# A change to a kernel

A Trainium2 kernel in raw Bass. Each change is traced through the code before it is run; then its result is given, and at the end why.

## The inputs

From the reference program:

~~~python
D_MODEL = 1024
BATCH = 1
SEQ = 1024
DEPTH = 1
HGRN_HEADS = 4
HGRN_DK = 128
HGRN_DV = 128
HGRN_WIDTH = HGRN_HEADS * HGRN_DK
CHUNK = 64
ATTN_HEADS = 8
ATTN_KV_HEADS = 2
ATTN_GROUP = ATTN_HEADS // ATTN_KV_HEADS
ATTN_HD = 64
ATTN_WIDTH = ATTN_HEADS * ATTN_HD
KV_WIDTH = ATTN_KV_HEADS * ATTN_HD
WINDOW = 128
BLOCK = 128
MIX_WIDTH = HGRN_HEADS * HGRN_DV + ATTN_WIDTH
PROJ_WIDTH = 4 * HGRN_WIDTH + ATTN_WIDTH + 2 * KV_WIDTH
SPLITS = [HGRN_WIDTH, 2 * HGRN_WIDTH, 3 * HGRN_WIDTH, 4 * HGRN_WIDTH,
          4 * HGRN_WIDTH + ATTN_WIDTH, 4 * HGRN_WIDTH + ATTN_WIDTH + KV_WIDTH]
D_FF = -(-8 * D_MODEL // (3 * 256)) * 256
EPS = 1e-6
NEG_INF = -1e30
kernel_name = "hymba_hgrn2_swa_sink_block"
_drawn_inputs = setup_inputs
def setup_inputs(seed: int = 0) -> dict:
    key = jax.random.key(seed)
    ks = jax.random.split(key, 14)
    f32 = jnp.float32
    nrm = lambda k, shape, scale: jax.random.normal(k, shape, f32) * scale
    return {
        "x": jax.random.normal(ks[0], (BATCH, SEQ, D_MODEL), f32),
        "norm1_gain": 1.0 + nrm(ks[1], (DEPTH, D_MODEL), 0.02),
        "w_in": nrm(ks[2], (DEPTH, D_MODEL, PROJ_WIDTH), D_MODEL ** -0.5),
        "hgrn_lb_logits": nrm(ks[3], (DEPTH + 1, HGRN_WIDTH), 0.5),
        "hgrn_out_gain": 1.0 + nrm(ks[4], (DEPTH, HGRN_DV), 0.02),
        "q_norm_gain": 1.0 + nrm(ks[5], (DEPTH, ATTN_HD), 0.02),
        "k_norm_gain": 1.0 + nrm(ks[6], (DEPTH, ATTN_HD), 0.02),
        "attn_sinks": nrm(ks[7], (DEPTH, ATTN_HEADS), 0.5),
        "w_out": nrm(ks[8], (DEPTH, MIX_WIDTH, D_MODEL), MIX_WIDTH ** -0.5),
        "norm2_gain": 1.0 + nrm(ks[9], (DEPTH, D_MODEL), 0.02),
        "w_ffn_gate": nrm(ks[10], (DEPTH, D_MODEL, D_FF), D_MODEL ** -0.5),
        "w_ffn_up": nrm(ks[11], (DEPTH, D_MODEL, D_FF), D_MODEL ** -0.5),
        "w_ffn_down": nrm(ks[12], (DEPTH, D_FF, D_MODEL), D_FF ** -0.5),
    }
def setup_inputs(seed=0):
    import zlib
    import numpy as np
    out = dict(_drawn_inputs(seed))
    spreads = {}
    factors = {'norm1_gain': 4.031,
     'hgrn_out_gain': 6.507,
     'q_norm_gain': 8.0,
     'k_norm_gain': 8.0,
     'attn_sinks': 64.0,
     'norm2_gain': 12.306}
    for name, (base, spread) in spreads.items():
        noise = np.random.default_rng([zlib.crc32(name.encode()), seed]).standard_normal(out[name].shape)
        drawn = base * np.exp(spread * noise) if base else spread * noise
        out[name] = __import__('jax').numpy.asarray(drawn.astype(out[name].dtype))
    for name, factor in factors.items():
        out[name] = (out[name] * factor).astype(out[name].dtype)
    return out
~~~

## The kernel

This version passes the check below. Parts that the changes do not touch are left out, as marked.

~~~python
from contextlib import ExitStack
import concourse.bass as bass
from concourse import mybir
ALU = mybir.AluOpType
ACT = mybir.ActivationFunctionType
AX = mybir.AxisListType
F32 = mybir.dt.float32
F32R = mybir.dt.float32r
BF16 = mybir.dt.bfloat16
I8 = mybir.dt.int8
P = 128
D = 1024
T = 1024
KT = D // P
HALF = 512
NH = 4
NC = T // P
HD = 64
AH, KVH = 8, 2
GRP = AH // KVH
VW = (NH * P + KVH * HD) // 2
F = 2816
FT = F // P
EPS = 1e-6
TINY = 1e-18
NEG = -1e30
LEVELS = 7
KB = 1024
N_PROJ = 5 + 3 * NH
N_UNITS = N_PROJ + 9
V_FIRST = 5
LAG = 3
H0_EXTRA = 6
OC_EXTRA = 4
OUT_EARLY = 14
TAIL = 2
def schedule():
    def proj(tiles):
        return [("P", 2 * u + half, part) for u in tiles for half in range(2) for part in range(4)]
    def tile(hd, j):
        return 5 + 3 * hd + j
    def out(group):
        parts = (2, 2, 1)[group]
        return [("O", 16 * group + g, part) for g in range(16) for part in range(parts)]
    def weights_after(d):
        if d[0] == "P" and d[1] % 2 == 1 and d[2] == 3:
            return d[1] // 2 + 2
        if d[0] == "O" and d[1] < 32 and d[1] % 4 == 3 and d[2] == 1:
            return N_PROJ + d[1] // 4 + 2
        return N_UNITS
    def mix(dense, steps, lead=0):
        res, k, n = [], 0, len(dense) - lead
        for seen, d in enumerate(dense, 1):
            res.append(d)
            if weights_after(d) < N_UNITS:
                res.append(("W", weights_after(d)))
            while k < len(steps) and seen >= lead and k * n <= (seen - lead) * len(steps):
                res += steps[k]
                k += 1
        for s in steps[k:]:
            res += s
        return res
# ... lines 63 to 67 left out
    def take(n):
        taken[0] += n
        return dense[taken[0] - n:taken[0]]
    order = [("W", 0), ("W", 1)]
    order += [("V", n, t) for n in range(2) for t in range(NC) if (n, t) > (0, V_FIRST)]
    for u in range(5):
        order += mix(proj([u]), [[("AM", u - 1)], [("AN", u - 1)]] if u else [], lead=3)
        order += [("AS", u)]
    order += mix(take(4), [[("AM", 4)], [("AN", 4)]], lead=2)
    units = 2 * NC
    steps = []
    for i in range(units + LAG + 1):
        steps.append([s for s in (("PV", i - LAG - 1), ("TR", i - LAG), ("SN", i - 2), ("SC", i), ("SE", i - 1))
                      if 0 <= s[1] < units])
    order += mix(take(20), steps[:units + LAG], lead=1)
    order += [("H1", 0)]
    steps = [steps[units + LAG], [("HK", 0)], [("HQ", 0)], [("HS", 0)], [("H2", 0)], [("LV", 0, 0)],
             [("KT", 0), ("KE", 0)], [("LV", 0, 1)]]
    order += mix(take(8 + H0_EXTRA), steps)
    for h in range(NH):
        last = h == NH - 1
        steps = []
        for lv in range(LEVELS):
            steps.append([("LM", h, lv)] + ([("LV", h, lv + 2)] if lv + 2 < LEVELS else []))
        if h:
            steps[1] += [("OM", h - 1)]
            steps[2] += [("ON", h - 1)]
        if last:
            steps[3] += [("FD", 1), ("FD", 0), ("MS", 6)]
            order += mix(take(n_p + 32 - taken[0]), steps)
            order += [("FD", 2), ("FD", 3), ("F", 0)]
            steps = [[("OC", h, c)] for c in range(NC)] + [[("OS", h)], [("OM", h)], [("ON", h)], [("MS", 7)]]
            steps[2] += [("F", 1)]
            steps[5] += [("F", 2)]
            order += mix(take(len(dense) - taken[0]), steps)
        else:
            if h == NH - 2:
                for step in mix(take(n_p - taken[0]), steps[:6]):
                    order += [step]
                    if step[:2] == ("P", 2 * N_PROJ - 1):
                        order += [("MS", step[2])]
                order += mix(take(TAIL), steps[6:])
            else:
                order += mix(take(24 * (h + 2) - taken[0]), steps)
            order += [("H1", h + 1)]
            steps = [[("OC", h, c)] for c in range(NC)] + [[("OS", h)]]
            steps[0] += [("HK", h + 1)]
            steps[1] += [("HQ", h + 1)]
            steps[3] += [("HS", h + 1)]
            steps[4] += [("H2", h + 1)]
            steps[5] += [("LV", h + 1, 0)]
            steps[7] += [("KT", h + 1)]
            steps[8] += [("KE", h + 1), ("LV", h + 1, 1)]
            if h == NH - 2:
                steps[6] += [("MS", 4)]
                steps[8] += [("MS", 5)]
                order += mix(take(OUT_EARLY - TAIL), steps)
            else:
                order += mix(take(8 + OC_EXTRA), steps, lead=1)
    order += [("FD", 4), ("FD", 5)] + [("O", 32 + g, 0) for g in range(4)] + [("NL", 0)]
    for m in range(KT):
        order += ([("NL", m + 1)] if m < KT - 1 else []) + [("N2", m)]
        order += [("O", 36 + 2 * m + half, 0) for half in range(2) if m < KT - 2]
    order += [("F", 3), ("F", 4), ("F", 5)]
    return order
def build(nc, xT, wv, wproj, wo_a, wo_b, wo_c, wg, wu, wd, gain1, gain2, lbl, ogain, qgain, kgain, sinks, yT):
    ctx = ExitStack()
    with ctx:
        used = {}
        def at(name, kb, shape, dt=F32):
            return nc.alloc_sbuf_tensor_at(name, shape, dt, offset=16640 + int(kb * KB))
        def sem(name):
            return ctx.enter_context(nc.semaphore(name))
# ... lines 141 to 146 left out
        S = at("S", 5.5, [P, 2, P])
        small = at("small", 6.5, [P, 120])
        g1, g2 = small[:, 0:8], small[:, 8:16]
# ... lines 150 to 185 left out
        K = at("K", 147, [P, T])
        Q = at("Q", 151, [P, T])
        B = at("B", 155, [P, T])
        DD = [at("D0", 159, [P, T]), at("D1", 163, [P, T])]
        M = [at("M0", 167, [P, T]), at("M1", 171, [P, T])]
        A = at("A", 175, [P, T])
        X0 = at("X0", 179, [P, T])
        KDT = at("KDT", 183, [P, NC, P])
# ... lines 194 to 196 left out
        def qi(hh):
            return rec[:, hh + 1, :] if hh < NH - 1 else X0[:, :]
        def on_tmp(hh):
            return (X0, X0, rawf, M[0])[hh]
        u2hi = at("u2hi", 39, [P, KT, T], F32R)
        u2lo = at("u2lo", 91, [P, KT, T], F32R)
# ... lines 203 to 212 left out
        ps = ctx.enter_context(nc.psum_tensor("ps", [P, 8, HALF], F32))
# ... lines 214 to 237 left out
        s_lvs, s_lve, s_lvm, s_lmm, s_cp = sem("lv_sub"), sem("lv_exp"), sem("lv_mul"), sem("lv_product"), sem("lv_kept")
# ... lines 239 to 242 left out
        s_omm, s_oadd = sem("out_group"), sem("out_added")
        s_nsq, s_nacc, s_nss, s_nln, s_nrs = (sem("n2_square"), sem("n2_added"), sem("n2_sum"), sem("n2_ln"),
                                              sem("n2_rstd"))
        s_u2hi, s_u2lo = sem("u2_hi"), sem("u2_lo")
        s_fraw = [sem(f"fraw{p}_in") for p in range(6)]
        s_fhi, s_flo = sem("ffn_w_hi"), sem("ffn_w_lo")
        s_gsc, s_gr = sem("gate_scaled"), sem("silu_scaled")
        s_fmm, s_silu, s_hid, s_hhi, s_hlo = (sem("gate_up_group"), sem("gate_silu"), sem("hidden"),
                                              sem("hidden_hi"), sem("hidden_lo"))
        s_dmm, s_dadd = sem("down_group"), sem("down_added")
        s_out = sem("y_out")
        order = schedule()
        N_CONST = 6
        NVP = 4
        KV = KT // NVP
        VP = KV * VW
        def nk(i):
            return P if i < 2 else 2 * P
        def tr_count(i):
            return i + 1 if i < 2 else 2 * i
        def unit_used(u):
            return (s_pmm, 2 * (u + 1)) if u < N_PROJ else (s_omm, 4 * (u - N_PROJ + 1))
        def out_bank(g):
            return (2 * N_PROJ + g) % 3 if g < 32 else (0, 1, 2, 7)[g % 4]
        def down_bank(first, g):
            return ((3, 4, 5, 6), (0, 1, 2, 7))[g // 4 % 2][g % 4] if first else g % 8
        def ffn_bank(first, p, half):
            return ((3, 4), (5, 6), (0, 1), (2, 7))[p][half] if first else 2 * p + half
        block = ctx.enter_context(nc.Block())
        @block.sync
        def _(sp):
            xv = xT.rearrange("(k p) t -> k p t", p=P)
            sp.dma_start(g1, gain1).then_inc(s_g1, 16)
            for k in range(KT):
                sp.dma_start(x[:, k, :], xv[k, :, :]).then_inc(s_x[k], 16)
                if k < NVP:
                    sp.dma_start(vraw[:, k * VP:(k + 1) * VP], wv[0, :, k * VP:(k + 1) * VP]).then_inc(s_vraw[k], 16)
            for dst, src in ((g2, gain2), (lb_in, lbl), (og, ogain), (sink, sinks), (qg, qgain), (kg, kgain)):
                sp.dma_start(dst, src).then_inc(s_const, 16)
            for step in order:
# ... lines 283 to 305 left out
                if step[0] == "FD":
                    p = step[1]
                    sp.wait_ge(*((s_on, 3), (s_kq, 8), (s_lmm, 2 * LEVELS * NH), (s_lmm, 2 * LEVELS * NH), (s_oc, 32), (s_on, 4))[p])
                    sp.dma_start(fraw[p][:, :], (wg[0], wu[0], wg[1], wu[1], wd[0], wd[1])[p]).then_inc(s_fraw[p], 16)
            with sp.Fori(0, FT // 2 - 1) as i:
# ... lines 311 to 322 left out
        def _(pool):
            n0 = [0]
            def step0(ins):
                n0[0] += 1
                ins.then_inc(s_pool0, 1)
                pool.wait_ge(s_pool0, n0[0])
            step0(nc.gpsimd.memset(ones[:, :], 1.0))
            step0(nc.gpsimd.memset(eps, EPS))
# ... lines 331 to 333 left out
            for k in range(1, KT):
                pool.wait_ge(s_sq, k + 1)
                if k > 1:
                    pool.wait_ge(s_acc, k - 1)
                nc.gpsimd.tensor_tensor(sq[:, 0, :], sq[:, 0, :], sq[:, 1 + k % 3, :], ALU.add).then_inc(s_acc, 1)
            step0(nc.gpsimd.memset(blk[:, :], 0.0))
# ... lines 340 to 347 left out
            for lv in range(LEVELS):
                L = 1 << lv
# ... lines 350 to 361 left out
            for step in order:
                if step[0] == "H1":
                    hh = step[1]
                    if hh == 0:
                        pool.wait_ge(s_tr, tr_count(2 * NC - 1))
                        nc.gpsimd.memset(A[:, :], 0.0).then_inc(s_setup, 1)
                    pool.wait_ge(s_sig, 3 * hh + 3)
                    gv = rawg[hh % 2]
                    nc.gpsimd.tensor_tensor(gv[:, :], gv[:, :], DD[0][:, :], ALU.mult).then_inc(s_gm, 1)
                elif step[0] == "H2":
                    hh = step[1]
                    pool.wait_ge(s_eb, 2 * hh + 1)
                    pool.wait_ge(s_kq, 2 * hh + 2)
                    if hh == NH - 1:
                        pool.wait_ge(s_on, 2)
                    nc.gpsimd.tensor_tensor(qi(hh), Q[:, :], DD[0][:, :], ALU.mult).then_inc(s_qi, 1)
                elif step[0] == "LV":
                    _, hh, lv = step
                    L = 1 << lv
                    if lv == 0:
                        pool.wait_ge(s_qi, hh + 1)
                    elif lv == 1:
                        pool.wait_ge(s_kt, 2 * hh + 2)
                    elif lv == 2:
                        pool.wait_ge(s_lmm, 14 * hh + 2)
                    else:
                        pool.wait_ge(s_lvm, 2 * (7 * hh + lv - 1))
                    b4 = B[:, :].rearrange("p (b l) -> p b l", l=2 * L)
                    mid = b4[:, :, L - 1:L].broadcast_to([P, T // (2 * L), 2 * L])
                    nc.gpsimd.tensor_tensor(DD[lv % 2][:, :].rearrange("p (b l) -> p b l", l=2 * L), b4, mid,
                                            ALU.subtract).then_inc(s_lvs, 1)
            for m in range(1, KT):
                pool.wait_ge(s_nsq, m + 1)
                if m > 1:
                    pool.wait_ge(s_nacc, m - 1)
                nc.gpsimd.tensor_tensor(nacc[:, :], nacc[:, :], nsq[:, m % 2, :], ALU.add).then_inc(s_nacc, 1)
            pool.wait_ge(s_nrs, 1)
            with pool.Fori(0, FT // 2) as i:
                for j in range(2):
                    for half in range(2):
                        pool.wait_ge(s_silu, 4 * i + (2 * j + half + 1))
                        gv = gate[j][:, half, :]
                        nc.gpsimd.tensor_tensor(gv, gv, nrs[:, half * HALF:(half + 1) * HALF], ALU.mult)\
                            .then_inc(s_gr, 1)
        @block.scalar
        def _(act):
            nc.scalar.preload_act_table_set("natural_log_exp_and_others")
            act.wait_ge(s_g1, 16)
            for k in range(KT):
                act.wait_ge(s_x[k], 16)
                nc.scalar.activation(uhi[:, k, :], x[:, k, :], ACT.Copy, scale=g1[:, k:k + 1]).then_inc(s_uhi, 1)
                if k < NVP:
                    act.wait_ge(s_vraw[k], 16)
# ... lines 415 to 420 left out
            act.wait_ge(s_ss, 2)
            nc.scalar.activation(rs[:, :], ps[:, 6:8, :], ACT.Ln, scale=1.0 / D, bias=eps).then_inc(s_ln, 1)
            act.wait_ge(s_ln, 1)
            nc.scalar.activation(rs[:, :], rs[:, :], ACT.Exp, scale=-0.5).then_inc(s_rs, 1)
            for i in range(NVP):
                act.wait_ge(s_vraw[i], 32)
# ... lines 427 to 432 left out
            def value_out(g):
                n, t = g // NC, g % NC
                act.wait_ge(s_vmm, g + 1)
                nc.scalar.activation(v[:, t, n * VW:(n + 1) * VW], ps[:, g % 8, 0:VW], ACT.Copy,
                                     scale=rtok[:, t:t + 1]).then_inc(s_vev, 1)
            for g in range(V_FIRST + 1):
                value_out(g)
            for step in order:
                kind = step[0]
                if kind == "W":
# ... lines 443 to 446 left out
                    n = 6 * P if N_PROJ + 4 <= u < N_PROJ + 8 else 8 * P
                    nc.scalar.activation(whi[u % 2][:, 0:n], wraw[u % 2][:, 0:n], ACT.Copy).then_inc(s_whi, 1)
                    if u == 1:
                        act.wait_ge(s_lb, 2)
# ... lines 451 to 459 left out
                elif kind == "AN":
# ... lines 461 to 466 left out
                    act.wait_ge(s_aln, i + 1)
                    nc.scalar.activation(ars[:, :], ars[:, :], ACT.Exp, scale=-0.5).then_inc(s_ars, 1)
                elif kind == "SE":
                    i = step[1]
# ... lines 471 to 479 left out
                elif kind == "TR":
                    i = step[1]
                    if i >= 2:
                        act.wait_ge(s_tr, tr_count(i) - 1)
                        act.wait_ge(s_pv, i)
                        nc.scalar.activation(pT[:, 0, :], ps[:, 5, :], ACT.Copy).then_inc(s_pte0, 1)
                elif kind == "PV":
                    i = step[1]
# ... lines 488 to 493 left out
                elif kind == "H1":
# ... lines 495 to 498 left out
                    else:
                        act.wait_ge(s_lvm, 14 * hh)
                    nc.scalar.activation(rawf[:, :], rawf[:, :], ACT.Sigmoid).then_inc(s_sig, 1)
                    nc.scalar.activation(DD[1][:, :], rawq[:, :], ACT.Sigmoid).then_inc(s_sig, 1)
                    nc.scalar.activation(DD[0][:, :], rawg[hh % 2][:, :], ACT.Sigmoid).then_inc(s_sig, 1)
                    nc.scalar.preload_act_table_set("natural_log_exp_and_others")
                    act.wait_ge(s_sig, 3 * hh + 1)
                    nc.scalar.activation(B[:, :], rawf[:, :], ACT.Ln, scale=omlb[:, hh:hh + 1],
                                         bias=lb[:, hh:hh + 1]).then_inc(s_lnf, 1)
                elif kind == "H2":
                    hh = step[1]
                    act.wait_ge(s_scan, hh + 1)
                    act.wait_ge(s_gm, hh + 1)
                    nc.scalar.activation(DD[0][:, :], B[:, :], ACT.Exp).then_inc(s_eb, 1)
                    if hh >= 2:
                        act.wait_ge(s_st, NC * (hh - 1))
                    nc.scalar.activation(ebt[:, 8 * (hh % 2):8 * (hh % 2) + 8], B[:, P - 1:T:P], ACT.Exp)\
                        .then_inc(s_eb, 1)
                    act.wait_ge(s_d2, hh + 1)
                    nc.scalar.activation(DD[1][:, :], DD[1][:, :], ACT.Exp).then_inc(s_e2, 1)
                elif kind == "KE":
                    hh = step[1]
                    for x2 in range(2):
                        act.wait_ge(s_kt, 2 * hh + x2 + 1)
                        if hh and not x2:
                            act.wait_ge(s_oc, NC * hh)
                        nc.scalar.activation(KDT[:, 4 * x2:4 * x2 + 4, :], ps[:, 3 + x2, :], ACT.Copy)\
                            .then_inc(s_kte, 1)
                elif kind == "LV":
                    _, hh, lv = step
                    L = 1 << lv
                    act.wait_ge(s_lvs, 7 * hh + lv + 1)
                    if lv == 0:
                        act.wait_ge(*((s_lmm, 14 * hh) if hh else (s_tr, tr_count(2 * NC - 1))))
                        nc.scalar.activation(M[1][:, :], DD[0][:, :], ACT.Exp, scale=-1.0).then_inc(s_lve, 1)
                        act.wait_ge(s_lve, 14 * hh + 1)
                        nc.scalar.activation(DD[0][:, :], DD[0][:, :], ACT.Exp).then_inc(s_lve, 1)
                        continue
                    dv = DD[lv % 2][:, :].rearrange("p (b u l) -> p b u l", u=2, l=L)
                    nc.scalar.activation(dv[:, :, 0, :], dv[:, :, 0, :], ACT.Exp, scale=-1.0).then_inc(s_lve, 1)
                    nc.scalar.activation(dv[:, :, 1, :], dv[:, :, 1, :], ACT.Exp).then_inc(s_lve, 1)
                elif kind == "OC":
# ... lines 541 to 546 left out
                elif kind == "OS":
                    hh = step[1]
                    act.wait_ge(s_oev, 2 * hh + 2)
                    if hh:
                        act.wait_ge(*((s_on1, hh), (s_kq, 2 * NH - 1), (s_lmm, 2 * LEVELS * NH))[hh - 1])
                    nc.scalar.activation(on_tmp(hh)[:, :], rec[:, hh, :], ACT.Square).then_inc(s_osq, 1)
                elif kind == "ON":
                    hh = step[1]
                    act.wait_ge(s_oss, 2 * hh + 2)
                    nc.scalar.activation(on_tmp(hh)[:, :], ps[:, 5:7, :], ACT.Ln, scale=1.0 / P, bias=eps)\
                        .then_inc(s_oln, 1)
                    act.wait_ge(s_oln, hh + 1)
                    nc.scalar.activation(on_tmp(hh)[:, :], on_tmp(hh)[:, :], ACT.Exp, scale=-0.5).then_inc(s_ors, 1)
                elif kind == "MS":
                    i = step[1]
                    if i < 4:
                        act.wait_ge(*((s_ufree, i + 1) if i < 3 else (s_pmm, 2 * N_PROJ)))
                        dst, src = mhi0[:, i, :], att[:, i, :]
                    else:
                        act.wait_ge(s_on, i - 3)
                        act.wait_ge(s_mlo, 4)
                        src = rec[:, i - 4, :]
                        dst = mhi1[:, i - 4, :] if i < 7 else mhi3[:, :]
                    nc.scalar.activation(dst, src, ACT.Copy).then_inc(s_mhi, 1)
                elif kind == "NL":
                    m = step[1]
                    act.wait_ge(s_oadd, 32 + 2 * m + 2)
                    nc.scalar.activation(u2hi[:, m, :], h[:, m, :], ACT.Copy, scale=g2[:, m:m + 1])\
                        .then_inc(s_u2hi, 1)
                    if m >= 3:
                        act.wait_ge(s_nacc, m - 2)
                    dst = nsq[:, m % 2, :] if m else nacc[:, :]
                    nc.scalar.activation(dst, h[:, m, :], ACT.Square).then_inc(s_nsq, 1)
                elif kind == "F":
                    p = step[1]
                    act.wait_ge(s_fraw[p], 16)
                    act.wait_ge(*((s_on, 3), (s_lmm, 2 * LEVELS * NH), (s_lmm, 2 * LEVELS * NH), (s_oc, 32), (s_on, 4), (s_omm, 48))[p])
                    nc.scalar.activation(fhi[p][:, :], fraw[p][:, :], ACT.Copy).then_inc(s_fhi, 1)
            act.wait_ge(s_nss, 2)
            nc.scalar.activation(nrs[:, 0:HALF], ps[:, 2, :], ACT.Ln, scale=1.0 / D, bias=eps).then_inc(s_nln, 1)
            nc.scalar.activation(nrs[:, HALF:T], ps[:, 7, :], ACT.Ln, scale=1.0 / D, bias=eps).then_inc(s_nln, 1)
            act.wait_ge(s_nln, 2)
            nc.scalar.activation(nrs[:, :], nrs[:, :], ACT.Exp, scale=-0.5).then_inc(s_nrs, 1)
            def ffn(i, last):
                for j in range(2):
                    for half in range(2):
                        act.wait_ge(s_gsc, 4 * i + (2 * j + half + 1))
                        nc.scalar.activation(gate[j][:, half, :], gate[j][:, half, :], ACT.Silu).then_inc(s_silu, 1)
                    for half in range(2):
                        act.wait_ge(s_hid, 4 * i + (2 * j + half + 1))
                        nc.scalar.activation(hidhi[:, j, half * HALF:(half + 1) * HALF], hid[:, half, :], ACT.Copy)\
                            .then_inc(s_hhi, 1)
                    for p in () if last else (2 * j, 2 * j + 1):
                        act.wait_ge(s_fraw[p], 16 * i + 32)
                        act.wait_ge(s_fmm, 8 * i + (2 * p + 2))
                        nc.scalar.activation(fhi[p][:, :], fraw[p][:, :], ACT.Copy).then_inc(s_fhi, 1)
                for p in () if last else (4, 5):
                    act.wait_ge(s_fraw[p], 16 * i + 32)
                    act.wait_ge(s_dmm, 16 * i + 16)
                    nc.scalar.activation(fhi[p][:, :], fraw[p][:, :], ACT.Copy).then_inc(s_fhi, 1)
            with act.Fori(0, FT // 2 - 1) as i:
                ffn(i, False)
            ffn(FT // 2 - 1, True)
        @block.tensor
        def _(pe):
            def three(out, whi_, wlo_, xhi_, xlo_, first, last):
                nc.tensor.matmul(out, whi_, xhi_, start=first, stop=False)
                nc.tensor.matmul(out, whi_, xlo_, start=False, stop=False)
                return nc.tensor.matmul(out, wlo_, xhi_, start=False, stop=last)
            def value_part(g, k):
                n, t = g // NC, g % NC
                tok, w = slice(t * P, (t + 1) * P), slice(k * VW, (k + 1) * VW)
                return three(ps[:, g % 8, 0:VW], uhi[:, k, tok], ulo[:, k, tok], vhi[n][:, w], vlo[n][:, w],
                             k == 0, k == KT - 1)
# ... lines 621 to 642 left out
            for step in order:
# ... lines 644 to 671 left out
                elif kind == "O":
# ... lines 673 to 676 left out
                    if part == 0:
                        if g < 3:
                            pe.wait_ge(s_pev, 2 * N_PROJ + g - 2)
                        elif g < 35:
                            pe.wait_ge(s_oadd, g - 2)
                        elif g == 35:
                            pe.wait_ge(s_st, NH * NC)
                        else:
                            pe.wait_ge(s_oadd, g - 3)
                        pe.wait_ge(s_wlo, u + 1)
                    for k in range(2 * part, min(2 * part + 2, n_k)):
# ... lines 688 to 746 left out
                    nc.tensor.matmul(out, v[:, n, vc], pT[:, 1, :], start=(n == 0), stop=True).then_inc(s_pv, 1)
                elif kind == "KT":
                    hh = step[1]
                    pe.wait_ge(s_kd, hh + 1)
                    if hh:
                        pe.wait_ge(s_cp, 14 * hh)
                        pe.wait_ge(s_st, NC * hh)
                    for c in range(NC):
                        mm = nc.tensor.transpose(ps[:, 3 + c // 4, (c % 4) * P:(c % 4 + 1) * P],
                                                 DD[1][:, c * P:(c + 1) * P], ident[:, :])
                        if c % 4 == 3:
                            mm.then_inc(s_kt, 1)
                elif kind == "LM":
                    _, hh, lv = step
                    pe.wait_ge(s_lvm, 2 * (7 * hh + lv + 1))
                    lhs, rhs = (M[lv % 2], M[lv % 2]) if lv else (DD[0], M[0])
                    if lv == 0:
                        pe.wait_ge(s_kte, 2 * hh + 2)
                    for c in range(NC):
                        done = 2 * (7 * hh + lv - 1) + c // 4 + 1
                        if c % 4 == 0 and lv:
                            pe.wait_ge(s_cp, done)
                        cs = slice(c * P, (c + 1) * P)
                        mm = nc.tensor.matmul(ps[:, 3 + c // 4, (c % 4) * P:(c % 4 + 1) * P], lhs[:, cs], rhs[:, cs],
                                              start=True, stop=True)
                        if c % 4 == 3:
                            mm.then_inc(s_lmm, 1)
                elif kind == "OC":
                    _, hh, c = step
                    if c == 0:
                        pe.wait_ge(s_cp, 14 * (hh + 1))
# ... lines 778 to 785 left out
                        .then_inc(s_kv, 1)
                    mm = nc.tensor.matmul(out, vh, A[:, cs], start=True, stop=(c == 0))
                    if c:
                        pe.wait_ge(s_st, NC * hh + c)
                        mm = nc.tensor.matmul(out, S[:, c % 2, :], qi(hh)[:, cs], start=False, stop=True)
                    mm.then_inc(s_oc, 1)
                elif kind == "OM":
                    hh = step[1]
                    pe.wait_ge(s_osq, hh + 1)
                    for half in range(2):
                        nc.tensor.matmul(ps[:, 5 + half, :], ones[:, :],
                                         on_tmp(hh)[:, half * HALF:(half + 1) * HALF],
                                         start=True, stop=True).then_inc(s_oss, 1)
                elif kind == "N2":
                    m = step[1]
                    pe.wait_ge(s_u2lo, m + 1)
                    for p in range(2):
                        if m == 0:
                            pe.wait_ge(s_flo, p + 1)
                        for half in range(2):
                            w, t = slice(m * P, (m + 1) * P), slice(half * HALF, (half + 1) * HALF)
                            mm = three(ps[:, ffn_bank(True, p, half), :], fhi[p][:, w], flo[p][:, w],
                                       u2hi[:, m, t], u2lo[:, m, t], m == 0, m == KT - 1)
                            if m == KT - 1:
                                mm.then_inc(s_fmm, 1)
            def ffn(i, first):
                for p in range(2 if first else 0, 4):
                    pe.wait_ge(s_flo, 6 * i + (p + 1))
                    for half in range(2):
                        t = slice(half * HALF, (half + 1) * HALF)
                        if first:
                            pe.wait_ge(*((s_oadd, 48) if p == 2 else (s_nln, half + 1)))
                        else:
                            pe.wait_ge(s_dadd, 16 * i + (2 * p + half) % 4 - 3)
                        for k in range(KT):
                            w = slice(k * P, (k + 1) * P)
                            mm = three(ps[:, ffn_bank(first, p, half), :], fhi[p][:, w], flo[p][:, w], u2hi[:, k, t],
                                       u2lo[:, k, t], k == 0, k == KT - 1)
                        mm.then_inc(s_fmm, 1)
                        if first and p == 2 and half == 0:
                            pe.wait_ge(s_nacc, KT - 1)
                            for x2 in range(2):
                                nc.tensor.matmul(ps[:, (2, 7)[x2], :], ones[:, :], nacc[:, x2 * HALF:(x2 + 1) * HALF],
                                                 start=True, stop=True).then_inc(s_nss, 1)
                for q in range(4):
                    for j in range(2):
                        if q == 0:
                            pe.wait_ge(s_flo, 6 * i + (4 + j + 1))
                            pe.wait_ge(s_hlo, 4 * i + (2 * j + 2))
                        for b in range(4):
                            m, half = 2 * q + b // 2, b % 2
                            if j == 0 and q > 1:
                                pe.wait_ge(s_dadd, 16 * i + (4 * (q - 2) + b + 1))
                            if j == 0 and q == 1 and b == 0:
                                pe.wait_ge(s_hid, 4 * i + 4)
                            w = slice(m * P, (m + 1) * P)
                            t = slice(half * HALF, (half + 1) * HALF)
                            mm = three(ps[:, down_bank(first, 4 * q + b), :], fhi[4 + j][:, w], flo[4 + j][:, w],
                                       hidhi[:, j, t], hidlo[:, j, t], j == 0, j == 1)
                            if j:
                                mm.then_inc(s_dmm, 1)
# ... lines 847 to 850 left out
        def _(dve):
            def ffn_weights_lo(p, n):
                dve.wait_ge(s_fhi, n)
                nc.vector.tensor_tensor(flo[p][:, :], fraw[p][:, :], fhi[p][:, :].bitcast(F32), ALU.subtract)\
                    .then_inc(s_flo, 1)
            def value_weights_lo(n, i):
                c = slice(i * VP, (i + 1) * VP)
                dve.wait_ge(s_vhi, NVP * n + i + 1)
                nc.vector.tensor_tensor(vlo[n][:, c], vraw[:, c], vhi[n][:, c].bitcast(F32), ALU.subtract)\
                    .then_inc(s_vlo, 1)
            for k in range(KT):
                dve.wait_ge(s_uhi, k + 1)
                nc.vector.scalar_tensor_tensor(ulo[:, k, :], x[:, k, :], g1[:, k:k + 1], uhi[:, k, :].bitcast(F32),
                                               ALU.mult, ALU.subtract).then_inc(s_ulo, 1)
                if k < NVP:
                    value_weights_lo(0, k)
# ... lines 867 to 869 left out
            nc.vector.tensor_tensor(lb_e.rearrange("p (r h) -> p r h", r=2), lb_in.rearrange("p (r h) -> p r h", r=2),
                                    lb_m.unsqueeze(1).broadcast_to([P, 2, 4]), ALU.subtract).then_inc(s_lb, 1)
            nc.vector.tensor_scalar(nsink, sink, -1.0, None, ALU.mult)
            nc.vector.tensor_scalar(qg, qg, HD ** -0.5, None, ALU.mult)
            for i in range(NVP):
                value_weights_lo(1, i)
            for step in order:
                kind = step[0]
                if kind == "W":
# ... lines 879 to 881 left out
                    nc.vector.tensor_tensor(wlo[u % 2][:, 0:n], wraw[u % 2][:, 0:n], whi[u % 2][:, 0:n].bitcast(F32),
                                            ALU.subtract).then_inc(s_wlo, 1)
                    if u == 1:
                        dve.wait_ge(s_lbact, 1)
# ... lines 886 to 888 left out
                        dve.wait_ge(s_lb, 4)
                        nc.vector.tensor_tensor(lb, lb_e[:, 0:4], lb_s, ALU.mult).then_inc(s_lb, 1)
                        nc.vector.tensor_tensor(omlb, lb_e[:, 4:8], lb_s, ALU.mult).then_inc(s_lb, 1)
                        dve.wait_ge(s_lb, 6)
                        nc.vector.tensor_scalar(nomlb, omlb, -1.0, None, ALU.mult).then_inc(s_lb, 1)
                        nc.vector.tensor_scalar(lb, lb, TINY, None, ALU.max).then_inc(s_lb, 1)
                elif kind == "P" and step[2] == 3:
# ... lines 896 to 903 left out
                    else:
# ... lines 905 to 908 left out
                        if j < 2 and hh:
                            dve.wait_ge(s_kq, 2 * hh - 1 + j)
                    nc.vector.tensor_tensor(dst, ps[:, g % 3, :], rs[:, cols], ALU.mult).then_inc(s_pev, 1)
                elif kind == "O" and step[2] == (1, 1, 0)[step[1] // 16]:
                    g = step[1]
# ... lines 914 to 917 left out
                    else:
                        dve.wait_ge(s_oadd, g - 15)
                    hv = h[:, m, half * HALF:(half + 1) * HALF]
                    nc.vector.tensor_tensor(hv, ps[:, out_bank(g), :], hv, ALU.add).then_inc(s_oadd, 1)
                elif kind == "AN":
                    i = step[1]
                    dve.wait_ge(s_ars, i + 1)
                    nc.vector.scalar_tensor_tensor(kq[:, i, :], kq[:, i, :], qg if i else kg, ars[:, :],
                                                   ALU.mult, ALU.mult).then_inc(s_an, 1)
                elif kind == "SC":
                    i = step[1]
# ... lines 929 to 965 left out
                elif kind == "HK":
                    hh = step[1]
                    dve.wait_ge(s_sig, 3 * hh + 1)
                    if hh:
                        dve.wait_ge(s_lvm, 14 * hh)
                    nc.vector.tensor_scalar(K[:, :], rawf[:, :], nomlb[:, hh:hh + 1], omlb[:, hh:hh + 1],
                                            ALU.mult, ALU.add).then_inc(s_kq, 1)
                elif kind == "HQ":
                    hh = step[1]
                    dve.wait_ge(s_sig, 3 * hh + 2)
                    nc.vector.scalar_tensor_tensor(Q[:, :], rawq[:, :], P ** -0.5, DD[1][:, :], ALU.mult, ALU.mult)\
                        .then_inc(s_kq, 1)
                elif kind == "HS":
                    hh = step[1]
                    dve.wait_ge(s_lnf, hh + 1)
                    nc.vector.tensor_tensor_scan(B[:, :], scan_keep[:, :], B[:, :], 0.0, ALU.mult, ALU.add)\
                        .then_inc(s_scan, 1)
                elif kind == "H2":
                    hh = step[1]
                    dve.wait_ge(s_scan, hh + 1)
                    dve.wait_ge(s_kq, 2 * hh + 2)
                    bc = B[:, :].rearrange("p (c t) -> p c t", t=P)
                    dv = DD[1][:, :].rearrange("p (c t) -> p c t", t=P)
                    nc.vector.tensor_tensor(dv, bc[:, :, P - 1:P].broadcast_to([P, NC, P]), bc, ALU.subtract)\
                        .then_inc(s_d2, 1)
                    dve.wait_ge(s_e2, hh + 1)
                    nc.vector.tensor_tensor(DD[1][:, :], K[:, :], DD[1][:, :], ALU.mult).then_inc(s_kd, 1)
                elif kind == "LV":
                    _, hh, lv = step
                    L = 1 << lv
                    dve.wait_ge(s_lve, 2 * (7 * hh + lv + 1))
                    if lv == 0:
                        if hh:
                            dve.wait_ge(s_lmm, 14 * hh)
                        nc.vector.tensor_tensor(M[0][:, :], Q[:, :], DD[0][:, :], ALU.mult).then_inc(s_lvm, 1)
                        dve.wait_ge(s_lvm, 14 * hh + 1)
                        nc.vector.tensor_tensor(DD[0][:, :], K[:, :], M[1][:, :], ALU.mult).then_inc(s_lvm, 1)
                        continue
                    if lv == 1:
                        dve.wait_ge(s_lvm, 14 * hh + 2)
                    else:
                        dve.wait_ge(s_lmm, 2 * (7 * hh + lv - 1))
                    for up, src in ((0, K), (1, Q)):
                        mv, sv, ev = (a[:, :].rearrange("p (b u l) -> p b u l", u=2, l=L)[:, :, up, :]
                                      for a in (M[lv % 2], src, DD[lv % 2]))
                        nc.vector.tensor_tensor(mv, sv, ev, ALU.mult).then_inc(s_lvm, 1)
                elif kind == "LM":
                    _, hh, lv = step
                    for x2 in range(2):
                        dve.wait_ge(s_lmm, 2 * (7 * hh + lv) + x2 + 1)
                        if lv == 0 and x2 == 0:
                            dve.wait_ge(*((s_oc, NC * hh) if hh else (s_setup, 2)))
                        if lv:
                            dve.wait_ge(s_cp, 2 * (7 * hh + lv - 1) + x2 + 1)
                        av = A[:, x2 * HALF:(x2 + 1) * HALF].rearrange("p (c t) -> p c t", t=P)
                        nc.vector.copy_predicated(av, lmask[:, lv, :].unsqueeze(1).broadcast_to([P, 4, P]),
                                                  ps[:, 3 + x2, :].rearrange("p (c t) -> p c t", t=P))\
                            .then_inc(s_cp, 1)
                elif kind == "OC":
# ... lines 1025 to 1027 left out
                    if c:
                        dve.wait_ge(s_st, NC * hh + c)
                        nc.vector.scalar_tensor_tensor(S[:, (c + 1) % 2, :], S[:, c % 2, :], ebt[:, 8 * (hh % 2) + c:8 * (hh % 2) + c + 1], st,
                                                       ALU.mult, ALU.add).then_inc(s_st, 1)
                    else:
                        dve.wait_ge(s_eb, 2 * hh + 2)
                        nc.vector.tensor_copy(S[:, 1, :], st).then_inc(s_st, 1)
                elif kind == "ON":
                    hh = step[1]
                    dve.wait_ge(s_ors, hh + 1)
                    nc.vector.scalar_tensor_tensor(rec[:, hh, :], rec[:, hh, :], og, on_tmp(hh)[:, :],
                                                   ALU.mult, ALU.mult).then_inc(s_on1, 1)
                    dve.wait_ge(s_on1, hh + 1)
                    dve.wait_ge(s_gm, hh + 1)
                    nc.vector.tensor_tensor(rec[:, hh, :], rec[:, hh, :], rawg[hh % 2][:, :], ALU.mult)\
                        .then_inc(s_on, 1)
                elif kind == "MS":
                    i = step[1]
                    dve.wait_ge(s_mhi, i + 1)
                    if i < 4:
                        dst, src, hi = mlo0[:, i, :], att[:, i, :], mhi0[:, i, :]
                    elif i < 7:
                        dst, src, hi = mlo1[:, i - 4, :], rec[:, i - 4, :], mhi1[:, i - 4, :]
                    else:
                        dst, src, hi = mlo3[:, :], rec[:, 3, :], mhi3[:, :]
                    nc.vector.tensor_tensor(dst, src, hi.bitcast(F32), ALU.subtract).then_inc(s_mlo, 1)
                elif kind == "NL":
                    m = step[1]
                    dve.wait_ge(s_u2hi, m + 1)
                    nc.vector.scalar_tensor_tensor(u2lo[:, m, :], h[:, m, :], g2[:, m:m + 1],
                                                   u2hi[:, m, :].bitcast(F32), ALU.mult, ALU.subtract)\
                        .then_inc(s_u2lo, 1)
                elif kind == "F":
                    ffn_weights_lo(step[1], step[1] + 1)
            def ffn(i, first, last):
                for j in range(2):
                    for half in range(2):
                        dve.wait_ge(s_fmm, 8 * i + (4 * j + half + 1))
                        if first and not j and not half:
                            dve.wait_ge(s_nrs, 1)
                        nc.vector.tensor_tensor(gate[j][:, half, :], ps[:, ffn_bank(first, 2 * j, half), :],
                                                nrs[:, half * HALF:(half + 1) * HALF], ALU.mult).then_inc(s_gsc, 1)
                    for half in range(2):
                        r = 2 * j + half
                        dve.wait_ge(s_fmm, 8 * i + (4 * j + 2 + half + 1))
                        dve.wait_ge(s_gr, 4 * i + (r + 1))
                        nc.vector.tensor_tensor(hid[:, half, :], ps[:, ffn_bank(first, 2 * j + 1, half), :],
                                                gate[j][:, half, :], ALU.mult).then_inc(s_hid, 1)
                    for half in range(2):
                        r = 2 * j + half
                        dve.wait_ge(s_hhi, 4 * i + (r + 1))
                        t = slice(half * HALF, (half + 1) * HALF)
                        nc.vector.tensor_tensor(hidlo[:, j, t], hid[:, half, :], hidhi[:, j, t].bitcast(F32),
                                                ALU.subtract).then_inc(s_hlo, 1)
                    for p in () if last else (2 * j, 2 * j + 1):
                        ffn_weights_lo(p, 6 * i + (6 + p + 1))
                for g in range(16):
                    m, half = g // 2, g % 2
                    dve.wait_ge(s_dmm, 16 * i + (g + 1))
                    if not first:
                        dve.wait_ge(s_dadd, 16 * i + (-16 + g + 1))
                    hv = h[:, m, half * HALF:(half + 1) * HALF]
                    nc.vector.tensor_tensor(hv, ps[:, down_bank(first, g), :], hv, ALU.add)\
                        .then_inc(s_dadd, 1)
                for p in () if last else (4, 5):
                    ffn_weights_lo(p, 6 * i + (6 + p + 1))
# ... lines 1094 to 1097 left out
def kernel(x, norm1_gain, w_in, hgrn_lb_logits, hgrn_out_gain, q_norm_gain, k_norm_gain, attn_sinks, w_out,
# ... lines 1099 to 1102 left out
    def tiles(w):
        k, n = w.shape
        return w.reshape(k // P, P, n // P, P).transpose(2, 1, 0, 3).reshape(n // P, P, k)
# ... lines 1106 to 1112 left out
    cols = [ak] + q_tiles
# ... lines 1114 to 1121 left out
    def pairs(rows):
        k = rows.shape[0]
        return tiles(rows).reshape(4, 2, P, k).transpose(0, 2, 1, 3).reshape(4, P, 2 * k)
# ... lines 1125 to 1145 left out
    args = [nc.dram_tensor(n, a.shape, mybir.dt.from_np(a.dtype), kind="ExternalInput").ap()
            for n, a in arrays.items()]
    y = nc.dram_tensor("yT", (D, T), F32, kind="ExternalOutput").ap()
# ... lines 1149 to 1152 left out
~~~

## The check

Each version is built for the chip and then run in the instruction-level simulator with its race detector on. The run must end, and the outputs must be finite and agree with the reference within bounds. A version can fail by a data race, a semaphore race, a deadlock, NaN or inf, wrong values, a read of memory that it has not written, or a refusal by the build. The simulator fills memory that was never written with NaN and refuses most reads of bytes that still belong to an earlier tile.

## Change 1, to the kernel above

~~~diff
--- before.py
+++ after.py
@@ -82,13 +82,16 @@
     order += mix(take(20), steps[:units + LAG], lead=1)
     order += [("H1", 0)]
     steps = [steps[units + LAG], [("HK", 0)], [("HQ", 0)], [("HS", 0)], [("H2", 0)], [("LV", 0, 0)],
-             [("KT", 0), ("KE", 0)], [("LV", 0, 1)]]
+             [("HD", 0)], [("LX", 0, 0), ("KT", 0), ("LV", 0, 2)], [("KE", 0), ("LV", 0, 1)]]
     order += mix(take(8 + H0_EXTRA), steps)
     for h in range(NH):
         last = h == NH - 1
         steps = []
         for lv in range(LEVELS):
-            steps.append([("LM", h, lv)] + ([("LV", h, lv + 2)] if lv + 2 < LEVELS else []))
+            steps.append([("LM", h, lv)])
+            for ahead in (1, 2) if lv == 0 else (2,):
+                steps[lv] += [("LX", h, lv + ahead)] if lv + ahead < LEVELS else []
+                steps[lv] += [("LV", h, lv + ahead + 2)] if lv + ahead + 2 < LEVELS else []
         if h:
             steps[1] += [("OM", h - 1)]
             steps[2] += [("ON", h - 1)]
@@ -116,7 +119,8 @@
             steps[3] += [("HS", h + 1)]
             steps[4] += [("H2", h + 1)]
             steps[5] += [("LV", h + 1, 0)]
-            steps[7] += [("KT", h + 1)]
+            steps[6] += [("HD", h + 1)]
+            steps[7] += [("LX", h + 1, 0), ("KT", h + 1), ("LV", h + 1, 2)]
             steps[8] += [("KE", h + 1), ("LV", h + 1, 1)]
             if h == NH - 2:
                 steps[6] += [("MS", 4)]
@@ -260,6 +264,8 @@
             return P if i < 2 else 2 * P
         def tr_count(i):
             return i + 1 if i < 2 else 2 * i
+        def first_in_halves(m):
+            return ((1, slice(0, HALF)), (2, slice(HALF, T))) if m == 0 else ((2, slice(0, T)),)
         def unit_used(u):
             return (s_pmm, 2 * (u + 1)) if u < N_PROJ else (s_omm, 4 * (u - N_PROJ + 1))
         def out_bank(g):
@@ -382,8 +388,6 @@
                         pool.wait_ge(s_qi, hh + 1)
                     elif lv == 1:
                         pool.wait_ge(s_kt, 2 * hh + 2)
-                    elif lv == 2:
-                        pool.wait_ge(s_lmm, 14 * hh + 2)
                     else:
                         pool.wait_ge(s_lvm, 2 * (7 * hh + lv - 1))
                     b4 = B[:, :].rearrange("p (b l) -> p b l", l=2 * L)
@@ -570,9 +574,10 @@
                     nc.scalar.activation(dst, src, ACT.Copy).then_inc(s_mhi, 1)
                 elif kind == "NL":
                     m = step[1]
-                    act.wait_ge(s_oadd, 32 + 2 * m + 2)
-                    nc.scalar.activation(u2hi[:, m, :], h[:, m, :], ACT.Copy, scale=g2[:, m:m + 1])\
-                        .then_inc(s_u2hi, 1)
+                    for x2, cols in first_in_halves(m):
+                        act.wait_ge(s_oadd, 32 + 2 * m + x2)
+                        nc.scalar.activation(u2hi[:, m, cols], h[:, m, cols], ACT.Copy, scale=g2[:, m:m + 1])\
+                            .then_inc(s_u2hi, 1)
                     if m >= 3:
                         act.wait_ge(s_nacc, m - 2)
                     dst = nsq[:, m % 2, :] if m else nacc[:, :]
@@ -759,7 +764,7 @@
                 elif kind == "LM":
                     _, hh, lv = step
                     pe.wait_ge(s_lvm, 2 * (7 * hh + lv + 1))
-                    lhs, rhs = (M[lv % 2], M[lv % 2]) if lv else (DD[0], M[0])
+                    lhs, rhs = (M[lv % 2], M[lv % 2]) if lv else (M[1], M[0])
                     if lv == 0:
                         pe.wait_ge(s_kte, 2 * hh + 2)
                     for c in range(NC):
@@ -798,11 +803,11 @@
                                          start=True, stop=True).then_inc(s_oss, 1)
                 elif kind == "N2":
                     m = step[1]
-                    pe.wait_ge(s_u2lo, m + 1)
                     for p in range(2):
                         if m == 0:
                             pe.wait_ge(s_flo, p + 1)
                         for half in range(2):
+                            pe.wait_ge(s_u2lo, m + 2 if m else half + 1)
                             w, t = slice(m * P, (m + 1) * P), slice(half * HALF, (half + 1) * HALF)
                             mm = three(ps[:, ffn_bank(True, p, half), :], fhi[p][:, w], flo[p][:, w],
                                        u2hi[:, m, t], u2lo[:, m, t], m == 0, m == KT - 1)
@@ -988,9 +993,11 @@
                     dv = DD[1][:, :].rearrange("p (c t) -> p c t", t=P)
                     nc.vector.tensor_tensor(dv, bc[:, :, P - 1:P].broadcast_to([P, NC, P]), bc, ALU.subtract)\
                         .then_inc(s_d2, 1)
+                elif kind == "HD":
+                    hh = step[1]
                     dve.wait_ge(s_e2, hh + 1)
                     nc.vector.tensor_tensor(DD[1][:, :], K[:, :], DD[1][:, :], ALU.mult).then_inc(s_kd, 1)
-                elif kind == "LV":
+                elif kind == "LX":
                     _, hh, lv = step
                     L = 1 << lv
                     dve.wait_ge(s_lve, 2 * (7 * hh + lv + 1))
@@ -998,11 +1005,10 @@
                         if hh:
                             dve.wait_ge(s_lmm, 14 * hh)
                         nc.vector.tensor_tensor(M[0][:, :], Q[:, :], DD[0][:, :], ALU.mult).then_inc(s_lvm, 1)
-                        dve.wait_ge(s_lvm, 14 * hh + 1)
-                        nc.vector.tensor_tensor(DD[0][:, :], K[:, :], M[1][:, :], ALU.mult).then_inc(s_lvm, 1)
+                        nc.vector.tensor_tensor(M[1][:, :], K[:, :], M[1][:, :], ALU.mult).then_inc(s_lvm, 1)
                         continue
                     if lv == 1:
-                        dve.wait_ge(s_lvm, 14 * hh + 2)
+                        dve.wait_ge(s_lmm, 14 * hh + 2)
                     else:
                         dve.wait_ge(s_lmm, 2 * (7 * hh + lv - 1))
                     for up, src in ((0, K), (1, Q)):
@@ -1053,10 +1059,11 @@
                     nc.vector.tensor_tensor(dst, src, hi.bitcast(F32), ALU.subtract).then_inc(s_mlo, 1)
                 elif kind == "NL":
                     m = step[1]
-                    dve.wait_ge(s_u2hi, m + 1)
-                    nc.vector.scalar_tensor_tensor(u2lo[:, m, :], h[:, m, :], g2[:, m:m + 1],
-                                                   u2hi[:, m, :].bitcast(F32), ALU.mult, ALU.subtract)\
-                        .then_inc(s_u2lo, 1)
+                    for x2, cols in first_in_halves(m):
+                        dve.wait_ge(s_u2hi, m + x2)
+                        nc.vector.scalar_tensor_tensor(u2lo[:, m, cols], h[:, m, cols], g2[:, m:m + 1],
+                                                       u2hi[:, m, cols].bitcast(F32), ALU.mult, ALU.subtract)\
+                            .then_inc(s_u2lo, 1)
                 elif kind == "F":
                     ffn_weights_lo(step[1], step[1] + 1)
             def ffn(i, first, last):
~~~

### Trace

**Step 1, the hunks in order.**
1. Head-0 lead-in: steps become HD; then LX 0, KT, LV 2; then KE, LV 1. The LM steps gain LX entries, with LX 1 and LX 2 both after LM 0.
2. Later heads: steps[6] gains HD, steps[7] gains LX 0, KT, LV 2, and steps[8] keeps KE, LV 1.
3. New helper `first_in_halves`, giving counts and column slices.
4. Pool LV: the branch for lv 2 waiting on `s_lmm` goes, so lv 2 waits on `s_lvm`. This touches DD[0].
5. Scalar NL: tile 0 is rounded in halves (`s_oadd`, `s_u2hi`, u2hi).
6. PE LM 0: lhs becomes M[1] instead of DD[0].
7. PE N2: the wait on `s_u2lo` moves into the half loop.
8. Vector H2 is split: the `s_kd` product moves to HD. LV on this engine becomes LX.
9. LX 0 writes M[1] in place; LX 1 waits on `s_lmm`.
10. Vector NL: halves, on `s_u2hi` and `s_u2lo`.

**Step 2, halves of tile 0 (hunks 3, 5, 7, 10).** For m = 0 the scalar waits are `s_oadd` 33 and 34, raising `s_u2hi` to 1 and 2; m = 1 waits 32+2+2 = 36 and raises it to 3. Vector waits are m + x2: 1, 2, then 3, and for m = 7 it is 9, the total of nine increments. PE waits 1 and 2 at m = 0, 3 at m = 1, 9 at m = 7. O group 32+2m+half is added in order, so 33 covers columns 0:512. `nacc`'s Square still follows the wait for 34. These counts agree.

**Step 3, the H2/HD split.** HD holds `dve.wait_ge(s_e2, hh + 1)` and the product K*DD[1] with its increment of `s_kd`. H2 precedes HD in the order, and KT on PE still waits `s_kd`. Scalar H2 raises `s_e2` after `s_d2`, which no later step feeds. Head 0 has HD before KT, and later heads have steps[6] before steps[7]. No name is lost.

**Step 4, LX 0 and LM 0.** Scalar LV 0 writes M[1] = exp(-DD[0]) and then DD[0] = exp(DD[0]), raising `s_lve` to 14hh+2. LX 0 waits `s_lve` 14hh+2, writes M[0] = Q*DD[0] and M[1] = K*M[1], raising `s_lvm` to 14hh+2. LM 0 waits `s_lvm` 2*(7hh+1) = 14hh+2 and multiplies M[1] by M[0]. The elementwise in-place product at the same addresses is consistent, and the dropped wait between the two products guarded an overwrite of DD[0] that is gone.

**Step 5, Pool LV 2 with `s_lmm` removed.** LV 2 overwrites DD[0]. It now takes the else branch: `s_lvm` >= 2*(7hh+1), i.e. both LX 0 products done. LM 0 no longer reads DD[0], so nothing else holds it. LX 2 writes M[0] only after `s_lmm` 14hh+2, and LX 1 writes M[1] only after the same count. Closed by those two waits.

**Step 6, could the reordered LV 2 and LV 1 hang?** Each engine walks one list, so Pool runs LV 0, LV 2, LV 1. `s_lvs` for hh = 0 goes 1 (LV 0), 2 (LV 2), 3 (LV 1). Scalar LV 2 waits `s_lvs` 7*0+2+1 = 3, so it stands until Pool LV 1 is done. Pool LV 1 waits `s_kt` 2, from PE KT, which needs `s_kd` from HD. KT does not need KE, which sits behind LV 2 on the scalar queue. For hh > 0, KT also needs `s_st` NC*hh, from the vector OC 7, which precedes LX 0 in steps[7]. No cycle shows. Scalar LV 1 then waits `s_lvs` 2, already 3, and Pool's LV 1 is indeed finished. The subtraction side is ordered.

**Step 7, do the counts on `s_lve` survive the same swap?** The scalar order is LV 0, LV 2, KE, LV 1. The `s_lve` values for hh = 0 are:
- LV 0: 1, 2 
- LV 2 (exp on DD[0]): 3, 4 
- LV 1 (exp on DD[1]): 5, 6 

The vector LX line is unchanged: `dve.wait_ge(s_lve, 2 * (7 * hh + lv + 1))`. For lv = 1 this is 4. That is met by LV 2's second exp, before scalar LV 1 has run either exp. For lv = 2 it is 6, met by LV 1's second exp, so LX 2 is safe. For lv = 3 it is 8, after LV 3, which is in order. Only LX 1 is wrong, and it is so in every head: 14hh+4 against a needed 14hh+6.

**Step 8, does something else order LX 1 behind LV 1's exps?** LX 1 reads `DD[lv % 2]` = DD[1], in both halves of each block (up 0 and up 1). Its other wait is `s_lmm` 14hh+2, from LM 0. LM 0 waits `s_lvm` 14hh+2 and `s_kte` 2hh+2. `s_kte` comes from the scalar KE, which comes before LV 1 on the scalar queue. So LM 0 proves only that KE is complete, and the two exps after it are unproven.

On the vector engine LX 1 follows LM 0's copy_predicated, whose waits are `s_lmm` and `s_setup` or `s_oc`; these do not include LV 1 either. No increment from scalar LV 1 reaches the vector engine before LX 1 through these waits.

**Step 9, could a dense step between LV 1 and LX 1 supply the edge?** A W step would, since vector W waits `s_whi`. For head 0 the lead-in takes 8+6 = 14 dense steps for 9 entries; entry 8 goes out once 8*14 <= 9*seen, at seen = 13. One more dense step follows, then the first of head 0, then LM 0 with LX 1 directly behind it. Counting 4+20+14 = 38 taken, these are dense numbers 37 to 39. If the left-out lines start the list at a tile boundary, a tile ends at 40, so neither a W nor a part-3 eviction falls in between. That start is left out and partly hidden, but the printed takes of 4, 20 and 14 fit it.

**Step 10, what follows.** Scalar LV 1 writes DD[1] in place with Exp, and the vector reads DD[1] for M[1] in LX 1, with no edge between them. LM 0's eight matmuls and the copies may make the timing benign, so values could come out right. The Trainium skill's overview states that engines run in parallel and synchronize only through semaphores, so timing is not an order.

**Step 11, remaining places.** Pool LV 3 waits `s_lvm` 14hh+4, after LX 1's reads. LX 3 writes M[1] after `s_lmm` 2*(7hh+2), i.e. LM 1. LV 4 waits 14hh+6. These hold.

**Step 12, weighing.** The lone fault is LX 1's threshold, kept from the old order LV 0, LV 1, LV 2. All increments come from one engine in one order, so it is not a semaphore ambiguity, and no cycle exists. The race detector is expected to report vector reads of DD[1] against scalar exps, in head 0 first. The forecast is a data race.

Verdict before the run: it fails with a data race (chance of passing: 4 in 100).

### Result

The version failed with a data race.

~~~text
RaceCondition: Single-core race (core 0)
READ(D1_92) without proper synchronization with prior op WRITE(D1_92) which is Activation instruction #186, but this READ is only synchronized with Activation instructions through #185.
Prior Instruction I-878 : ACT Activation wait:S[lv_sub]>=2 out=[dt.float32@D1_92_set:[[1024, 128], [4, 256], [1, 2]]] in=[dt.float32@D1_92_set:[[1024, 128], [4, 256], [1, 2]], 0, -1, 0] func=ActivationFunctionType.Exp  update:S[lv_exp]++1
Current Instruction I-5096 : DVE TensorTensor wait:S[lv_product]>=2 out=[dt.float32@M1_94_set:[[1024, 128], [4, 256], [1, 2]]] in=[dt.float32@K_88_set:[[1024, 128], [4, 256], [1, 2]], dt.float32@D1_92_set:[[1024, 128], [4, 256], [1, 2]]] op=AluOpType.mult  update:S[lv_mul]++1
~~~

## Trying a fix

Step 7 found it: I-5096 is head 0's LX 1, I-878 the first exp of scalar LV 1 on DD[1]. A repair must make LX 1 wait for `s_lve` 14hh+6; the vector wait is the one place that keeps the new order.

~~~diff
--- before.py
+++ after.py
@@ -1001,5 +1001,5 @@
                     _, hh, lv = step
                     L = 1 << lv
-                    dve.wait_ge(s_lve, 2 * (7 * hh + lv + 1))
+                    dve.wait_ge(s_lve, 2 * (7 * hh + (3 if lv == 1 else lv + 1)))
                     if lv == 0:
                         if hh:
~~~

For head 0, LX 1 now waits for `s_lve` 6, the second exp of LV 1; LX 0 keeps 2, LX 2 keeps 6 and LX 3 keeps 8. LV 1 on the scalar engine does not need LX 1, so no cycle arises. Its own `s_lvs` wait of 2 is weak, but LV 2 ahead of it already waited for 3. The remaining risk is a fault in left-out lines or the halved NL steps. Chance of passing: 90 in 100.

The patched version passed the check.

The pass confirms that raising LX 1's wait closes the race with no deadlock or second fault in the simulator; the patched version was not run on a chip. It cures, keeps the new order and gives up only a start of LX 1 before LV 1's exps. "must" and "the one place" are too strong: a PE wait for the same count before LM 0 would also serve. Scalar LV 2 still waits `s_lvs` 7hh+3, though its own subtraction gives 7hh+2.

## Why change 1 failed

Where one engine raises a semaphore in its queue order, as the scalar engine raises `s_lve`, a count proves only the increments up to it in that order. Before the change the scalar engine issued LV 0, LV 1, LV 2, and that order made the index-based threshold of vector LV 1, now LX 1, name scalar LV 1's second Exp. The Trainium skill's architecture overview calls unsynchronized access to one memory by two engines a real hazard, so a chip could read the data before the Exp. Not run on a chip.

The trace in hindsight. The forecast was right, and step 7 decided it. Step 1 slips in listing KT among what steps[7] gains, since KT was already there. Step 9 rested on left-out lines, the start of the dense list; the message settles that no eviction or W step gave an edge in head 0. Step 7's "it is so in every head" holds for the count. In head 3 vector MS 5, which waits `s_mhi` 6 from the scalar engine after LV 1, would still order LX 1, so step 10's "with no edge between them" is too wide for that head. The patched version keeps the lines and the order that steps 2 to 6 and 11 examine, apart from LX 1's raised wait, and its pass is consistent with those steps, step 6's finding of no cycle included.

To carry over. When a change reorders steps that increment one shared semaphore, recount which step now supplies each waited value; a threshold computed from the step's index is sure to stay right only while the steps are issued in index order.
